# A change to a kernel

A Trainium2 kernel in raw Bass. Each change is traced through the code before it is run; then its result is given, and at the end why.

## The inputs

From the reference program:

~~~python
D_MODEL = 1024
BATCH = 1
SEQ = 512
DEPTH = 1
DEC_BATCH = 1
DEC_SEQ = 64
PAST_LEN = 256
CHUNK = 64
Q_BLOCK = 128
EPS = 1e-5
CONV_CH = 512
CONV_WIDTH = 31
MLA_HEADS = 8
Q_LORA = 384
KV_LORA = 256
QK_NOPE = 64
QK_ROPE = 32
V_HEAD = 64
ROPE_BASE = 10000.0
MLA_SCALE = (QK_NOPE + QK_ROPE) ** -0.5
MEM_TOKENS = 256
MEM_HEADS = 4
MEM_HEAD_DIM = 128
MEM_SCALE = MEM_HEAD_DIM ** -0.5
N_BRANCH = 3
N_GROUPS = 4
EXPERTS_PER_GROUP = 8
TOP_K = 2
D_EXPERT = 256
DEEPNORM_ALPHA = (2.0 * DEPTH) ** 0.25
DEEPNORM_BETA = (8.0 * DEPTH) ** -0.25
IN_GLU = 2 * CONV_CH
IN_QDOWN = Q_LORA
IN_KVDOWN = KV_LORA + QK_ROPE
IN_MEMQ = MEM_HEADS * MEM_HEAD_DIM
IN_GATE = N_BRANCH * D_MODEL
D_IN = IN_GLU + IN_QDOWN + IN_KVDOWN + IN_MEMQ + IN_GATE
SPLIT_POINTS = (IN_GLU, IN_GLU + IN_QDOWN, IN_GLU + IN_QDOWN + IN_KVDOWN, IN_GLU + IN_QDOWN + IN_KVDOWN + IN_MEMQ)
kernel_name = 'hybrid_conv_mla_memx_hmoe_stream'
~~~

The reference program's inputs, by name, type and shape:

~~~text
x_prompt: float32 [1, 512, 1024]
x_sample: float32 [1, 64, 1024]
cache_conv: float32 [1, 1, 30, 512]
cache_mla_latent: float32 [1, 1, 256, 256]
cache_mla_krope: float32 [1, 1, 256, 32]
cache_mem_k: float32 [1, 1, 256, 4, 128]
cache_mem_v: float32 [1, 1, 256, 4, 128]
mem_prompt: float32 [1, 256, 1024]
w_in: float32 [1, 1024, 5280]
b_gate: float32 [1, 3072]
w_dw: float32 [1, 31, 512]
b_dw: float32 [1, 512]
g_cn: float32 [1, 512]
b_cn: float32 [1, 512]
w_co: float32 [1, 512, 1024]
g_qa: float32 [1, 384]
w_uq: float32 [1, 384, 768]
g_kva: float32 [1, 256]
w_uk: float32 [1, 256, 8, 64]
w_uv: float32 [1, 256, 8, 64]
w_mo: float32 [1, 512, 1024]
w_mem_k: float32 [1, 1024, 512]
w_mem_v: float32 [1, 1024, 512]
w_mem_o: float32 [1, 512, 1024]
w_out: float32 [1, 1024, 1024]
g_ln1: float32 [1, 1024]
b_ln1: float32 [1, 1024]
w_group: float32 [1, 1024, 4]
b_group: float32 [1, 4]
w_router: float32 [1, 1024, 32]
b_router: float32 [1, 32]
w_e1: float32 [1, 4, 8, 1024, 256]
w_e3: float32 [1, 4, 8, 1024, 256]
w_e2: float32 [1, 4, 8, 256, 1024]
g_ln2: float32 [1, 1024]
b_ln2: float32 [1, 1024]
~~~

## The kernel

This version passes the check below. Parts that the changes do not touch are left out, as marked.

~~~python
from contextlib import ExitStack
import numpy as np
import concourse.bass as bass
from concourse import mybir
F32 = mybir.dt.float32
F32R = mybir.dt.float32r
BF16 = mybir.dt.bfloat16
I32 = mybir.dt.int32
ALU = mybir.AluOpType
ACT = mybir.ActivationFunctionType
AX = mybir.AxisListType
D = 1024
TP, TS = 512, 64
T = TP + TS
HT = T // 2
PAST = 256
# ... lines 17 to 20 left out
QK = NOPE + ROPE
QL, KVL = 384, 256
KEYS = TP + PAST + TS
MH, MD, MT = 4, 128, 256
EPS = 1e-5
ALPHA = 2.0 ** 0.25
NG, NE_G, FE = 4, 8, 256
NE = NG * NE_G
KT = D // 128
CAP = 128
NB = 7
NR = 5
NCH = -(-T // CAP)
HALF = CAP // 2
TILES = [(i * 128, 128) for i in range(4)] + [(TP, TS)]
NT = len(TILES)
OUT_ORDER = (0, 4, 1, 2, 3)
OUT_AT = {tt: n for n, tt in enumerate(OUT_ORDER)}
N_PLAIN = 2
K_PARTS = 6
SKIP = 1 << 14
CHUNK = 64
MASK_ROWS = 4
SEG = 64
NSEG = T // SEG
PSEG = TP // SEG
GLU_A = (5 * SEG, 4 * SEG)
JOBS = []
for _c in range(4):
# ... lines 50 to 56 stand in the diff
JOB = {n: i for i, n in enumerate(JOBS)}
PAIR = {n: i % 4 for i, n in enumerate(JOBS)}
# ... lines 59 to 65 stand in the diff
ITEMS = []
for _c in range(4):
    ITEMS += [(f"glu_b{_c}", 1024, f"glu_b{_c}"), (f"glu_a{_c}", 1024, f"glu_a{_c}")]
ITEMS += [(n, 256 if n == "kr" else 1024, n) for n in ("q0", "q1", "q2", "kv0", "kv1", "kr", "mq0", "mq1", "mq2", "mq3")]
ITEMS += [(f"mk{i}", 1024, f"mk{i}") for i in range(4)] + [(f"mv_{i}", 1024, "mv1") for i in range(4)]
ITEMS += [("uq0", 768, "un1"), ("uq1", 768, "un3"), ("uq2", 768, "ur1"), ("uk", 1024, "uk3"), ("uv", 1024, "uv6")]
for _j in range(8):
    _order = ("g0", "g1", "comx", "g2", "xo") if _j else ("g0", "g1", "g2", "comx", "xo")
    ITEMS += [(f"{_n}_{_j}", 512 if _n == "xo" else 1024, {"comx": "ym", "xo": "yx"}.get(_n, _n) + f"_{_j}") for _n in _order]
# ... lines 75 to 80 stand in the diff
assert all(W_BUF[n] == n % 2 for n in W_BUF if n > SP_AT["mv_3"])
CONV_STEPS = [("glu_a0", None, 0), ("glu_b1", None, 0), ("glu_a1", 0, 4), ("glu_b2", None, 7), ("glu_a2", 1, 5), ("glu_b3", None, 7),
              ("glu_a3", 2, 5), ("q0", None, 7), ("q1", 3, 5)] + [(n, None, 7) for n in ("q2", "kv0", "kv1", "mq0", "mq1", "mq2", "mq3")]
MEM_UNITS = [("mem", i, h) for i in range(NT) for h in range(MH)]
MLA_UNITS = [("mla", i, h) for tiles in ((0, 3), (1, 2), (4,)) for p in range(0, NH, 2) for i in tiles for h in (p, p + 1)]
S_BANK = (0, 1, 6, 7)
LEAD = 4
N_FIXED = 6
N_RANK = NE - N_FIXED
RANK_UNITS = ([[(r, 0, 128)] for r in (0, 1)] + [[(r, 32, 96), (r + 22, 0, 32)] for r in (2, 3)] +
              [[(r + 6, 0, HALF), (r, HALF, HALF)] for r in range(4, 10)] +
              [[(r + 2 * n, 96 - 32 * n, 32) for n in range(4)] for r in (16, 17)])
UNIT_ORDER = (2, 3, 4, 5, 0, 6, 7, 8, 10, 1, 11, 9)
STREAM = [("expert", e) for e in range(N_FIXED)]
STAGES = [(i, [(2 * i, 0, HALF), (2 * i + 1, HALF, HALF)]) for i in range(N_FIXED // 2)]
for _n in UNIT_ORDER:
    STAGES += [(N_FIXED // 2 + _n, [(len(STREAM) + i, r0, nr) for i, (_, r0, nr) in enumerate(RANK_UNITS[_n])])]
    STREAM += [("rank", r) for r, _, _ in RANK_UNITS[_n]]
NS = len(STAGES)
NCOL = NS + NS % 2
N_LATE = 3
PAIRED = (0, 1, 3)
N_OUT = NS - N_LATE
N_FIX_COL = N_FIXED // 2
LAST_OF_4 = max(s for s in range(NE) if s % NB == 4)
HALVED = [s + NB for s, _, _ in STAGES[0][1]]
LAST = [s for s, _, _ in STAGES[NS - 1][1]]
STAGE_OF = {s: u for u, (_, members) in enumerate(STAGES) for s, _, _ in members}
assert len(STREAM) == NE and sorted(r for k, r in STREAM if k == "rank") == list(range(N_RANK))
def key_tiles(kind, i):
# ... lines 111 to 114 left out
    return [(4, TP, 128), (5, TP + 128, 128), (6, TP + PAST, TS)]
def program(nc, a, o):
    ctx = ExitStack()
    with ctx:
# ... lines 119 to 184 left out
        WH = nc.alloc_sbuf_tensor_at("w_hi", [128, 2, SLOT], F32R, offset=base + 4 * WHL)
# ... lines 186 to 191 left out
        MEM_HI = nc.alloc_sbuf_tensor_at("mem_hi", [128, KT, MT], F32R, offset=base + 4 * (BR + 2304))
        MEM_LO = nc.alloc_sbuf_tensor_at("mem_lo", [128, KT, MT], F32R, offset=base + 4 * (QGo + 1152))
# ... lines 194 to 198 left out
        QH, GH = QG[:, 0:4608], QG[:, 4608:14848]
        norms = QH[:, 0:1152].rearrange("p (n t) -> p n t", n=2)
        memT = QH[:, 1152:3200].rearrange("p (k m) -> p k m", k=KT)
# ... lines 202 to 206 left out
        mkT = GH[:, 2304:4352].rearrange("p (s h m) -> p s h m", s=2, h=MH)
        mv = GH[:, 4352:6400].rearrange("p (s k n) -> p s k n", s=2, k=2)
# ... lines 209 to 213 left out
        M_LO = nc.alloc_sbuf_tensor_at("merged_lo", [128, KT, T], F32R, offset=base + 4 * QGo)[:, :, 128:TP]
# ... lines 215 to 225 left out
        WF = region("proj_tmp", WFo, 8256)
        qd = WF[:, 0:1728].rearrange("p (c t) -> p c t", c=3)
        cos = WF[:, 1728:2304]
        sin = WF[:, 2304:2880]
        krot = WF[0:32, 2880:3712]
        rp = WF[:, 3712:5440].rearrange("p (n t) -> p n t", n=3)
        ck = WF[:, 5440:7104].rearrange("p (c t) -> p c t", c=2)
        cnorm = WF[:, 7104:8256].rearrange("p (n t) -> p n t", n=2)
# ... lines 234 to 273 left out
        in_mem = sem("in_mem")
        in_cache = sem("in_cache")
# ... lines 276 to 285 left out
        dve_chain = sem("dve_chain")
# ... lines 287 to 292 left out
        w_hi = sem("w_hi_done")
# ... lines 294 to 301 left out
        kr_read = sem("kr_read")
        lat_sum = sem("lat_sum")
        conv_sum = sem("conv_sum")
# ... lines 305 to 310 left out
        mem_out = sem("mem_out")
# ... lines 312 to 320 left out
        krot_ready = sem("krot_ready")
        mem_proj = sem("mem_proj")
        ur_raw = sem("ur_raw")
        ur_rot = sem("ur_rot")
        qk_ready = sem("qk_ready")
        kr_copied = sem("kr_copied")
# ... lines 327 to 393 left out
        def pair(name):
            p = PAIR[name]
            return PS[:, 2 * p:2 * p + 2, :]
        def half(name, s, m=128, n=HT):
            return PS[0:m, 2 * (PAIR[name]) + s, 0:n]
        def both(name, m=128, n=HT):
            return PS[0:m, 2 * (PAIR[name]):2 * (PAIR[name]) + 2, 0:n]
        def wait_job(eng, name):
            eng.wait_ge(job_done, JOB[name] + 1)
        def read_of(name):
            kind = name.rstrip("0123456789")
            i = int(name[len(kind):] or 0)
            if kind.endswith("_") and kind[0] in "gy":
                gates = {"g0_": 0, "g1_": 1, "g2_": 2}
                return (gate_sig, 3 * i + gates[kind] + 1) if kind in gates else (gate_mul, 3 * i + {"yc_": 0, "ym_": 1, "yx_": 2}[kind] + 1)
            return {
                "glu_b": (glu_sig, i + 1), "glu_a": (glu_raw, i + 1), "q": (lat_raw, i + 1), "kv": (lat_raw, i + 4),
                "kr": (kr_read, 1), "kr_sum": (kr_read, 2), "q_ss": (lat_std, 1), "kv_ss": (lat_std, 2), "mk": (mem_proj, i + 5),
                "mv": (mem_proj, i + 9), "mq": (mem_proj, i + 1), "conv_mean": (mean_read, 1), "conv_var": (conv_dev, 1),
                "un": (qk_ready, 2 * i + 2), "ur": (ur_raw, i + 1), "uk": (qk_ready, 2 * i + 10), "uv": (qk_ready, i + 17),
                "c": (ln1_res, OUT_AT.get(i, 0) + 1), "t": (x1T_ready, OUT_AT.get(i, 0) + 1), "l": (lg_ready, OUT_AT.get(i, 0) + 1),
            }[kind]
        def split(ap):
            return ap.rearrange("p (s t) -> p s t", s=2)
        def released(name):
            if name in SP_AT:
                return (w_lo, SP_AT[name] + 1)
            return (job_done, JOB[ITEMS[ITEM[name]][2]] + 1)
        def parts_read(name):
            if name[:3] == "mv_" and name != "mv_3":
                return (mv_used, int(name[3:]) + 1)
            return (job_done, JOB[ITEMS[ITEM[name]][2]] + 1)
        def w_high(n):
            return WH2[:, :] if W_BUF[n] == 2 else WH[:, W_BUF[n], :]
        def w_low(n):
            return WL2[:, :] if W_BUF[n] == 2 else WL[:, W_BUF[n], :]
        def w_item(name):
            return ring[:, ITEM[name] % RING, :]
        MEM_LAST, MLA_LAST = len(MEM_UNITS), len(MEM_UNITS) + len(MLA_UNITS)
        UNITS = MEM_UNITS + MLA_UNITS
        GROUPS = []
        for u in UNITS:
            if u[:2] not in GROUPS:
                GROUPS.append(u[:2])
        group_of = [GROUPS.index(u[:2]) for u in UNITS]
# ... lines 439 to 445 stand in the diff
            eng.wait_ge(w_hi, n + 1)
            if n >= 1:
                eng.wait_ge(w_lo, n)
            eng.tensor_tensor(w_low(n)[:, 0:size], ring[:, i % RING, 0:size], w_high(n)[:, 0:size].bitcast(F32),
                              ALU.subtract).then_inc(w_lo, 1)
        block = ctx.enter_context(nc.Block())
        @block.sync
        def _(sp):
            def src(name):
                for key in ("glu_b", "glu_a"):
                    if name.startswith(key):
                        return a["w_glu_t"][int(name[5:]) + 4 * (key == "glu_a")]
                if name[0] == "q":
                    return a["w_q_t"][int(name[1:])]
                if name == "kr":
                    return a["w_kr_t"]
                if name[:2] == "kv":
                    return a["w_kv_t"][int(name[2:])]
                if name[:2] == "mk":
                    return a["w_mk_t"][int(name[2:])]
                if name[:2] == "mv":
                    return a["w_mv_t"][int(name[3:])]
                if name[:2] == "mq":
                    return a["w_mq_t"][int(name[2:])]
                if name[:2] == "uq":
                    return a["w_uq_t"][int(name[2:])]
                if name == "uk":
                    return a["w_uk_t"]
                if name == "uv":
                    return a["w_uv_t"]
                j = int(name.split("_")[1])
# ... lines 477 to 497 left out
            for i, (name, n, _) in enumerate(ITEMS):
# ... lines 499 to 508 left out
                if name == "glu_a1":
                    sp.dma_start(memT, a["memT"]).then_inc(in_mem, 16)
                    sp.dma_start(cos, a["rope_cos"]).then_inc(in_mem, 16)
                    sp.dma_start(sin, a["rope_sin"]).then_inc(in_mem, 16)
                if name == "glu_a2":
                    sp.dma_start(krot[:, TP:TP + PAST], a["past_krope_T"]).then_inc(in_cache, 16)
                    for c in range(2):
                        sp.dma_start(ck[:, c, TP:TP + PAST], a["past_lat_T"][c]).then_inc(in_cache, 16)
                if name == "glu_a3":
                    sp.dma_start(mkT[:, 1], a["mem_k_T"]).then_inc(in_cache, 16)
                    sp.dma_start(mv[:, 1], a["cache_mem_v"]).then_inc(in_cache, 16)
# ... lines 520 to 522 left out
                if name == "uv":
                    sp.wait_ge(mem_out, 32)
# ... lines 525 to 527 left out
                    for dst, key, n in ((qh, "mask_q", T), (kh, "mask_k", KEYS)):
# ... lines 529 to 567 left out
            for u in range(NS + 1):
                if u < NS:
                    for s, _, _ in STAGES[u][1]:
# ... lines 571 to 583 left out
                if u >= 1:
                    for s, _, _ in STAGES[u - 1][1]:
# ... lines 586 to 630 left out
            sp.wait_ge(mem_out, 32)
            sp.wait_ge(out_sem, 16 * (NT + 1))
        @block.tensor
        def _(pe):
# ... lines 635 to 649 left out
            def product(name, it, xh, xl, nk, at=0, first=False, cols=(HT, HT)):
                n = SP_AT[it]
# ... lines 652 to 665 left out
            def total(name, nk, buf):
                begin(name)
                for k in range(nk):
                    for s in range(2):
                        mm = pe.matmul(half(name, s), ones[:, :], buf[:, k, HT * s:HT * s + HT],
                                       start=(k == 0), stop=(k == nk - 1))
                mm.then_inc(job_done, 1)
            def scores(n):
# ... lines 674 to 678 left out
                if kind == "mem":
                    mm = pe.matmul(out[:, 0:MT], memq[:, h, t0:t0 + nr], mkT[:, i // 4, h, :], start=True, stop=True)
# ... lines 681 to 684 left out
                else:
                    mm = pe.matmul(out[:, 0:PAST + TS], qh[0:QK, h, t0:t0 + nr], kh[0:QK, h, TP:KEYS], start=True, stop=True)
# ... lines 687 to 694 left out
            for kk in range(2):
                for s in range(2):
                    for q in range(4):
                        k = 2 * q + kk
                        mm = pe.matmul(PS[ROPE * q:ROPE * q + ROPE, 2 * (PAIR["kr"]) + s, 0:HT], w[:, k, :],
                                       x_raw[:, k, HT * s:HT * s + HT], start=(kk == 0), stop=(kk == 1))
            mm.then_inc(job_done, 1)
            for name in ("mq0", "mq1", "mq2", "mq3"):
# ... lines 703 to 706 left out
            pe.wait_ge(kr_read, 1)
            for s in range(2):
                mm = pe.matmul(half("kr_sum", s, ROPE), fold[:, :], rp[:, 2, HT * s:HT * s + HT], start=True, stop=True)
            mm.then_inc(job_done, 1)
            pe.wait_ge(lat_sum, 2)
            total("q_ss", 1, sq)
            total("kv_ss", 1, rp)
            for h in range(MH):
                n = SP_AT[f"mk{h}"]
                begin(f"mk{h}")
                pe.wait_ge(w_lo, n + 1)
                for k in range(KT):
                    for i, (w, x) in enumerate(((w_high(n), MEM_HI), (w_high(n), MEM_LO), (w_low(n), MEM_HI))):
                        mm = pe.matmul(half(f"mk{h}", 0, 128, MT), w[:, 128 * k:128 * k + 128], x[:, k, :],
# ... lines 721 to 724 left out
            for i in range(4):
                if i == 3:
                    pe.wait_ge(mem_proj, 8)
                    for n in range(LEAD):
                        scores(n)
                v = SP_AT[f"mv_{i}"]
                pe.wait_ge(w_lo, v + 1)
                for kk in range(2):
                    k = 2 * i + kk
                    for m in range(2):
                        for r, (x, w) in enumerate(((MEM_HI, w_high(v)), (MEM_HI, w_low(v)), (MEM_LO, w_high(v)))):
                            mm = pe.matmul(half(f"mv{m}", 0, 128, 512), x[:, k, 128 * m:128 * m + 128], w[:, 512 * kk:512 * kk + 512],
# ... lines 737 to 741 left out
            def turn(n):
# ... lines 743 to 748 left out
                for j, (_, c0, nk) in enumerate(kts):
# ... lines 750 to 752 left out
            def values(last):
# ... lines 754 to 756 left out
                units = (last,) if kind == "mem" else (last - 1, last)
                pe.wait_ge(pt_evac, last + 1)
                if h < len(units) and g >= 2:
                    pe.wait_ge(ot_evac, g - 1)
                kts = key_tiles(kind, i)
                w = MD // len(units)
                for j, (kt, _, nk) in enumerate(kts):
                    for r, n in enumerate(units):
                        hh = UNITS[n][2]
                        v = mv[0:nk, i // 4, kt, hh * w:(hh + 1) * w] if kind == "mem" else V[0:nk, kt, hh * w:(hh + 1) * w]
                        c = h // len(units)
                        mm = pe.matmul(PS[r * w:(r + 1) * w, 4 + g % 2, 128 * c:128 * c + nr], v,
                                       PT[kind][0:nk, n % 4, 128 * j:128 * j + nr], start=(j == 0), stop=(j == len(kts) - 1))
                        if j == len(kts) - 1:
                            mm.then_inc(pv_done, 1)
            def attend(first, end):
                for n in range(first + 3, end + 5):
                    if first + LEAD <= n < end:
                        scores(n)
                    if first <= n - 3 < end:
                        turn(n - 3)
                    if first <= n - 4 < end and (UNITS[n - 4][0] == "mem" or UNITS[n - 4][2] % 2):
                        values(n - 4)
            pe.wait_ge(mem_proj, 10)
            pe.wait_ge(in_cache, 80)
            attend(0, MEM_LAST)
            pe.wait_ge(ot_evac, N_MEM_G)
            pe.wait_ge(qn_ready, 3)
            for i in range(3):
# ... lines 786 to 798 stand in the diff
                    pe.wait_ge(qk_ready, 8 + 8)
                    pe.wait_ge(ur_rot, 2)
                    pe.wait_ge(kr_copied, 1)
                    pe.wait_ge(in_mask, 32)
                    for n in range(MEM_LAST, MEM_LAST + LEAD):
                        scores(n)
                begin(f"uv{kt}")
                nk = 128 if kt < 6 else TS
                for k in range(2):
                    mm = pe.matmul(half(f"uv{kt}", 0, nk, 512), ck[:, k, 128 * kt:128 * kt + nk], w[:, k, :],
                                   start=(k == 0), stop=(k == 1))
                mm.then_inc(job_done, 1)
            pe.wait_ge(conv_sum, 2)
            total("conv_var", 1, csq)
            pe.wait_ge(qk_ready, 8 + 8 + 7)
            pe.wait_ge(conv_dev, 1)
            attend(MEM_LAST, MLA_LAST)
            pe.wait_ge(ot_evac, N_G)
            for j in range(8):
                proj(f"g0_{j}")
                proj(f"g1_{j}")
                if j == 0:
                    proj("g2_0")
                pe.wait_ge(z_split, 4)
                product(f"yc_{j}", f"comx_{j}", BH["z"], BL["z"], 4)
                pe.wait_ge(om_split, NT)
                product(f"ym_{j}", f"comx_{j}", BH["om"], BL["om"], 4, at=512)
                if j > 0:
                    proj(f"g2_{j}")
                pe.wait_ge(ox_split, 4)
                product(f"yx_{j}", f"xo_{j}", BH["ox"], BL["ox"], 4)
            def out_proj(tt):
# ... lines 831 to 834 left out
                for k in range(KT):
# ... lines 836 to 845 left out
                    for n, (m, w) in enumerate(parts):
                        for s in range(2):
                            r0 = TS * s if nr == TS else 0
                            mm = pe.matmul(PS[r0:r0 + nr, 2 * (PAIR[f"c{tt}"]) + s, :], m, w[:, 512 * s:512 * s + 512],
# ... lines 850 to 853 left out
            def keep_warm(out, n):
                for _ in range(n):
                    pe.matmul(out[:, 0:KT * 36], ones[:, :], wr[:, :, :].rearrange("p k e -> p (k e)"), start=True, stop=True)
            def turn_x1(tt):
# ... lines 858 to 860 left out
                for k in range(KT):
                    mm = pe.transpose(PS[:, 2 * (PAIR[f"t{tt}"]) + k // 4, 128 * (k % 4):128 * (k % 4) + nr],
# ... lines 863 to 875 left out
            for name in JOBS[JOB["c0"]:]:
# ... lines 877 to 948 left out
            def hidden_step(u):
# ... lines 950 to 953 left out
                for k in range(KT):
                    if u == 0 and k == 4:
                        table()
                    for s, _, _ in members(u):
# ... lines 958 to 972 left out
            def result_step(u):
# ... lines 974 to 976 left out
                for s, _, _ in members(u):
# ... lines 978 to 1055 left out
        def _(act):
            chain = [0]
            def link(ins):
                chain[0] += 1
                ins.then_inc(act_chain, 1)
                act.wait_ge(act_chain, chain[0])
            parts = [0]
            def high_parts(upto):
                while parts[0] <= SP_AT[upto]:
# ... lines 1065 to 1070 left out
                    act.activation(w_high(n)[:, 0:size], ring[:, i % RING, 0:size], ACT.Copy).then_inc(w_hi, 1)
# ... lines 1072 to 1088 left out
            for i in range(2):
# ... lines 1090 to 1092 left out
                act.activation(rp[:, i, :], kvd[:, i, :], ACT.Square).then_inc(lat_sq, 1)
            act.wait_ge(const_ready, 4)
            wait_job(act, "kr")
            act.activation(split(rp[:, 2, :]), both("kr"), ACT.Copy).then_inc(kr_read, 1)
            act.wait_ge(in_mem, 48)
            link(act.activation(MEM_HI[:, :, :], memT, ACT.Copy))
            for h in range(MH):
                high_parts(("mq2", "mq3", "mk0", "mk1")[h])
                wait_job(act, f"mq{h}")
                act.activation(split(memq[:, h, :]), both(f"mq{h}"), ACT.Copy, scale=MD ** -0.5).then_inc(mem_proj, 1)
            high_parts("mk2")
            wait_job(act, "kr_sum")
            act.activation(split(rp[0:32, 2, :]), both("kr_sum", 32), ACT.Copy).then_inc(kr_read, 1)
            wait_job(act, "q_ss")
            act.activation(split(norms[:, 0, :]), both("q_ss"), ACT.Sqrt, bias=eps[:, :], scale=1.0 / QL).then_inc(lat_std, 1)
            wait_job(act, "kv_ss")
            act.activation(split(norms[:, 1, :]), both("kv_ss"), ACT.Sqrt, bias=eps[:, :], scale=1.0 / KVL).then_inc(lat_std, 1)
            act.activation(warm[:, :], eps[:, :], ACT.Exp)
            for h in range(MH):
                wait_job(act, f"mk{h}")
                act.activation(mkT[:, 0, h, :], half(f"mk{h}", 0, 128, MT), ACT.Copy).then_inc(mem_proj, 1)
                high_parts(("mk3", "mv_0", "mv_1", "mv_2")[h])
            high_parts("mv_3")
# ... lines 1116 to 1154 left out
            for m in range(2):
                wait_job(act, f"mv{m}")
                act.activation(mv[:, 0, m, :], half(f"mv{m}", 0, 128, 512), ACT.Copy).then_inc(mem_proj, 1)
# ... lines 1158 to 1160 left out
            act.wait_ge(mem_out, 32)
            act.wait_ge(qn_ready, 3)
            act.wait_ge(ck_ready, 2)
            act.wait_ge(krot_ready, 1)
            act.wait_ge(in_cache, 80)
            for i in range(4):
                wait_job(act, f"un{i}")
                for s in range(2):
                    act.activation(split(qh[0:64, 2 * i + s, :]), PS[64 * s:64 * s + 64, 2 * (PAIR[f"un{i}"]):2 * (PAIR[f"un{i}"]) + 2, 0:HT],
                                   ACT.Copy, scale=QK ** -0.5).then_inc(qk_ready, 1)
            for i in range(2):
                wait_job(act, f"ur{i}")
                act.activation(split(rp[:, 2 * i, :]), both(f"ur{i}"), ACT.Copy, scale=QK ** -0.5).then_inc(ur_raw, 1)
            for i in range(4):
                wait_job(act, f"uk{i}")
                for s in range(2):
                    act.activation(kh[0:64, 2 * i + s, :].rearrange("p (s t) -> p s t", s=2),
                                   PS[64 * s:64 * s + 64, 2 * (PAIR[f"uk{i}"]):2 * (PAIR[f"uk{i}"]) + 2, 0:416],
                                   ACT.Copy).then_inc(qk_ready, 1)
            for i in range(7):
                nk = 128 if i < 6 else TS
                wait_job(act, f"uv{i}")
                act.activation(V[0:nk, i, :], half(f"uv{i}", 0, nk, 512), ACT.Copy).then_inc(qk_ready, 1)
# ... lines 1184 to 1192 left out
            wait_job(act, "conv_var")
            act.activation(split(cnorm[:, 1, :]), both("conv_var"), ACT.Copy, scale=1.0 / CH).then_inc(conv_dev, 1)
# ... lines 1195 to 1197 left out
            act.activation(cnorm[:, 1, :], cnorm[:, 1, :], ACT.Sqrt, bias=eps[:, :]).then_inc(conv_dev, 1)
# ... lines 1199 to 1201 left out
            act.wait_ge(ur_rot, 2)
# ... lines 1203 to 1208 left out
            for j in range(8):
                for n in range(3):
                    high_parts((f"comx_{j}", f"g2_{j}", "xo_0" if j == 0 else f"g0_{j + 1}" if j < 7 else "xo_7")[n])
                    wait_job(act, f"g{n}_{j}")
                    if j >= 2:
                        act.wait_ge(merged_ready, j - 1)
                    act.activation(split(gate[:, j % 2, n, :]), both(f"g{n}_{j}"), ACT.Sigmoid,
# ... lines 1216 to 1223 left out
            for k in range(K_PARTS):
                act.wait_ge(merged_ready, k + 1)
                act.activation(M_HI[k][:, :], merged[:, k, 128:TP], ACT.Copy).then_inc(out_hi, 1)
# ... lines 1227 to 1316 left out
            for tt in range(NT):
                nr = TILES[tt][1]
                total, less_mean, var, std = (gm[0:nr, i, tt:tt + 1] for i in range(4))
                act.wait_ge(ln2_mean, tt + 1)
                act.activation(less_mean, total, ACT.Copy, scale=-1.0 / D).then_inc(ln2_var, 1)
# ... lines 1322 to 1326 left out
        def _(dve):
            chain = [0]
            def link(ins):
                chain[0] += 1
                ins.then_inc(dve_chain, 1)
                dve.wait_ge(dve_chain, chain[0])
            for k in range(KT):
                dve.wait_ge(x_hi, k + 1)
                dve.tensor_tensor(XL[:, k, :], x_raw[:, k, :], XH[:, k, :].bitcast(F32), ALU.subtract).then_inc(x_lo, 1)
            left = {}
            last = [None]
            def taps(n):
                for _ in range(n):
                    c = max(left, key=lambda c: (left[c] > 0, c != last[0], left[c]))
                    j = CW - left[c]
                    dst = zT[:, c, :].rearrange("p (s t) -> p s t", s=NSEG)
                    src = U[:, c, :, j:j + SEG]
                    if j == 0:
                        dve.wait_ge(u_ready, c + 1)
                        ins = dve.tensor_scalar(dst, src, wdw[:, c, 0:1], vec[:, 0, c:c + 1], ALU.mult, ALU.add)
                    else:
                        dve.wait_ge(tap_done[c], j)
                        ins = dve.scalar_tensor_tensor(dst, src, wdw[:, c, j:j + 1], dst, ALU.mult, ALU.add)
                    ins.then_inc(tap_done[c], 1)
                    left[c] -= 1
                    last[0] = c
            def glu_product(c):
                wait_job(dve, f"glu_a{c}")
                dve.wait_ge(glu_sig, c + 1)
                dve.wait_ge(const_ready, 4)
                for s, s0, ns in ((0, 0, 5), (1, 5, 4)):
                    ins = dve.tensor_tensor(U[:, c, s0:s0 + ns, PAD:PAD + SEG],
                                            half(f"glu_a{c}", s, 128, GLU_A[s]).rearrange("p (s t) -> p s t", s=ns),
                                            sq[:, c, SEG * s0:SEG * (s0 + ns)].rearrange("p (s t) -> p s t", s=ns), ALU.mult)
                ins.then_inc(glu_raw, 1)
            def segment_heads(c):
                dve.wait_ge(glu_raw, c + 1)
                dve.tensor_copy(U[:, c, 1:PSEG, 0:PAD], U[:, c, 0:PSEG - 1, SEG:SEG + PAD]).then_inc(u_ready, 1)
            for item, c, n in CONV_STEPS:
                if c == 0:
                    dve.wait_ge(in_small, 96)
                if c is not None:
                    glu_product(c)
                    taps(1 if c else 0)
                    segment_heads(c)
                    left[c] = CW
                low_part(dve, SP_AT[item])
                if item == "mq3":
                    dve.wait_ge(lat_sq, 5)
# ... lines 1376 to 1404 stand in the diff
                nk = sum(k[2] for k in key_tiles(kind, i))
                dve.wait_ge(score_done, n + 1)
                if n >= 8:
                    dve.wait_ge(exp_done, n - 7)
                dve.tensor_reduce(nb[0:nr, n % 8:n % 8 + 1], PS[0:nr, S_BANK[n % 4], 0:nk], AX.X, ALU.max, negate=True).then_inc(max_done, 1)
            def normalise(n):
                kind, i, h = UNITS[n]
                nr = TILES[i][1]
                nk = sum(k[2] for k in key_tiles(kind, i))
                dve.wait_ge(exp_done, n + 1)
                link(dve.reciprocal(rinv[0:nr, n % 8:n % 8 + 1], rs[0:nr, n % 8:n % 8 + 1]))
                dve.tensor_scalar(Pb[kind][0:nr, n % 4, 0:nk], Pb[kind][0:nr, n % 4, 0:nk], rinv[0:nr, n % 8:n % 8 + 1], None,
                                  ALU.mult).then_inc(p_norm, 1)
            def attend(first, end, between):
                for n in range(first, end + 1):
                    if n < end:
                        row_max(n)
                    if first <= n - 1 < end:
# ... lines 1423 to 1428 stand in the diff
            dve.tensor_copy(kh[64:96, :, :], krot.unsqueeze(1).to_broadcast([32, NH, KEYS])).then_inc(kr_copied, 1)
            taps(sum(left.values()))
            for c in range(4):
                dve.wait_ge(tap_done[c], CW)
            dve.tensor_tensor(cnorm[:, 0, :], zT[:, 0, :], zT[:, 1, :], ALU.add)
            link(dve.tensor_tensor(cnorm[:, 1, :], zT[:, 2, :], zT[:, 3, :], ALU.add))
# ... lines 1435 to 1440 stand in the diff
                link(dve.tensor_tensor(rp[:, 1, :], rp[:, 1, :], sin, ALU.mult))
# ... lines 1442 to 1449 stand in the diff
                    for c in range(4):
                        dve.tensor_tensor(zT[:, c, :], zT[:, c, :], cnorm[:, 0, :], ALU.subtract).then_inc(conv_cent, 1)
            def conv_squares(n):
                if n == 0:
                    dve.wait_ge(conv_sq, 4)
                    dve.tensor_tensor(csq[:, 0, :], csq[:, 0, :], csq[:, 1, :], ALU.add)
                    link(dve.tensor_tensor(csq[:, 2, :], csq[:, 2, :], csq[:, 3, :], ALU.add))
                    dve.tensor_tensor(csq[:, 0, :], csq[:, 0, :], csq[:, 2, :], ALU.add).then_inc(conv_sum, 1)
                if n == 3:
                    low_part(dve, SP_AT["g0_0"])
            attend(MEM_LAST, MLA_LAST, conv_squares)
            dve.wait_ge(conv_dev, 2)
            link(dve.reciprocal(cnorm[:, 1, :], cnorm[:, 1, :]))
            for c in range(4):
                dve.tensor_tensor(zT[:, c, :], zT[:, c, :], cnorm[:, 1, :], ALU.mult).then_inc(conv_norm, 1)
            for c in range(4):
                dve.wait_ge(z_hi, c + 1)
                dve.tensor_tensor(BL["z"][:, c, :], zT[:, c, :], BH["z"][:, c, :].bitcast(F32), ALU.subtract).then_inc(z_split, 1)
            for j in range(8):
                for n, name in enumerate(("yc", "ym", "yx")):
                    if name == "yx" and j < 7:
                        low_part(dve, SP_AT[f"g0_{j + 1}"])
                    wait_job(dve, f"{name}_{j}")
                    dve.wait_ge(gate_sig, 3 * j + n + 1)
                    dve.tensor_tensor(split(gate[:, j % 2, n, :]), split(gate[:, j % 2, n, :]), both(f"{name}_{j}"),
                                      ALU.mult).then_inc(gate_mul, 1)
            for k in range(K_PARTS):
                dve.wait_ge(out_hi, K_PARTS + k + 1)
                dve.tensor_tensor(M_LO[:, k, :], merged[:, k, 128:TP], M_HI[k][:, :].bitcast(F32), ALU.subtract).then_inc(out_lo, 1)
            for k in range(K_PARTS):
                dve.wait_ge(out_read, k + 1)
                dve.tensor_tensor(W_OUT_LO[:, k, :], w_out[:, k, :], W_OUT_HI[:, k, :].bitcast(F32), ALU.subtract).then_inc(out_lo, 1)
# ... lines 1482 to 1487 left out
            for n, tt in enumerate(OUT_ORDER):
# ... lines 1489 to 1491 left out
                if nr == TS:
                    for s in range(2):
                        cols = slice(512 * s, 512 * s + 512)
                        ins = dve.scalar_tensor_tensor(x1[0:nr, tt, cols], xtok[0:nr, n % 2, cols], ALPHA,
                                                       PS[TS * s:TS * s + TS, 2 * (PAIR[f"c{tt}"]) + s, :],
# ... lines 1497 to 1511 left out
                link(dve.scalar_tensor_tensor(x1[0:nr, tt, :], x1[0:nr, tt, :], mva[0:nr, n % 2, 0:1], lnbc[0:nr, 0, :],
                                              ALU.subtract, ALU.mult))
# ... lines 1514 to 1530 left out
            dve.tensor_tensor(g4[:, 0], lg[:, :, 0:NG], wide(gm[:, 0], NG), ALU.subtract).then_inc(route_dve, 1)
# ... lines 1532 to 1540 left out
            dve.tensor_tensor(gm[:, 4], gm[:, 2], gm[:, 1], ALU.subtract).then_inc(route_dve, 1)
# ... lines 1542 to 1599 left out
            dve.tensor_tensor(by_step[:, 2], by_step[:, 2], by_step[:, 1], ALU.subtract)
# ... lines 1601 to 1603 left out
            link(dve.scalar_tensor_tensor(base_of[:, N_FIXED:], by_step[:, 2], 0.5, by_step[:, 0], ALU.mult, ALU.subtract))
# ... lines 1605 to 1645 left out
            link(dve.tensor_tensor(w_rest[:, 0, :], flat(wsel[:, :, :]), w_split[:, 0, :], ALU.subtract))
            link(dve.tensor_copy(w_split[:, 1, :], w_rest[:, 0, :]))
            link(dve.tensor_tensor(w_split[:, 2, :], w_rest[:, 0, :], w_split[:, 1, :], ALU.subtract))
# ... lines 1649 to 1659 left out
            def result_step(u):
                dve.wait_ge(e_y, u + 1)
                col = STAGES[u][0]
                if u >= N_OUT:
                    n = u - N_OUT
                    for h in range(2):
                        cols = slice(512 * h, 512 * h + 512)
                        dve.wait_ge(late_rows, 2 * n + h + 1)
                        ins = dve.scalar_tensor_tensor(late_lo[n][:, cols], result_banks(u)[:, h, :], w_slot[:, col:col + 1],
                                                       late_hi[n][:, cols].bitcast(F32), ALU.mult, ALU.subtract)
# ... lines 1670 to 1765 left out
        def _(pool):
            chain = [0]
            def link(ins):
                chain[0] += 1
                ins.then_inc(pool_chain, 1)
                pool.wait_ge(pool_chain, chain[0])
# ... lines 1772 to 1775 left out
            def low_parts(upto):
                while parts[0] <= SP_AT[upto]:
                    if parts[0] not in LOW_BY_DVE:
                        low_part(pool, parts[0])
                    parts[0] += 1
            low_parts("glu_b0")
# ... lines 1782 to 1786 left out
            link(pool.tensor_tensor(fold[:, :], fold[:, :], ident[:, 64:96], ALU.add))
            pool.tensor_tensor(fold[:, :], fold[:, :], ident[:, 96:128], ALU.add).then_inc(fold_ready, 1)
            pool.wait_ge(fold_ready, 1)
            pool.memset(onesb[:, :], 1.0)
            link(pool.memset(tri[:, :], 1.0))
            pool.affine_select(out=tri[:, :], in_=tri[:, :], compare_op=ALU.is_gt, fill=0.0, base=0,
                               pattern=[[1, 128]], channel_multiplier=-1)
            for i in range(NE_G):
                pool.memset(desc[:, i:i + 1], float(NE_G - i))
            pool.iota(iota_i[:, :], pattern=[[1, NCH * NE]], base=0, channel_multiplier=0)
            pool.iota(icol_i[:, :], pattern=[[1, NCOL]], base=-(N_FIXED // 2), channel_multiplier=0)
            for e in range(N_FIXED):
                pool.memset(base_of[:, e:e + 1], float(e % 2))
                pool.memset(col_of[:, e:e + 1], float(e // 2 - N_FIXED // 2))
            pool.iota(rowid_i[:, 0, :], pattern=[[128, NT]], base=1, channel_multiplier=1)
            link(pool.iota(rowid_i[:, 1, :], pattern=[[128, NT]], base=T + 1, channel_multiplier=1))
            link(pool.tensor_copy(iota[:, :], iota_i[:, :]))
            pool.tensor_copy(icol[:, :], icol_i[:, :])
            by_c = iota_i[:, 0:CAP].rearrange("p (a b c two) -> p a b c two", a=4, b=8, c=2)
            pool.iota(by_c[:, :, :, :, 0], pattern=[[32, 4], [1, 8], [16, 2]], base=0, channel_multiplier=0)
            pool.iota(by_c[:, :, :, :, 1], pattern=[[32, 4], [-1, 8], [16, 2]], base=15, channel_multiplier=0)
            link(pool.iota(iota_i[:, CAP:CAP + NE], pattern=[[-1, NE]], base=NE - 1, channel_multiplier=0))
            pool.tensor_copy(irow[:, :], iota_i[:, 0:CAP])
            pool.tensor_copy(tie[:, :], iota_i[:, CAP:CAP + NE])
            link(pool.tensor_copy(rowid[:, :, :], rowid_i[:, :, :]))
            pool.tensor_scalar(part[:, :], rowid[:, 0, 0:1], -1.0, None, ALU.add)
            link(pool.iota(rowid_i[:, :, :], pattern=[[T, 2], [128, NT]], base=0, channel_multiplier=0))
            link(pool.memset(eps_2[:, :], EPS * (2 / ALPHA) ** 2))
            pool.tensor_copy(offset[:, :], rowid_i[:, :, :].rearrange("p c t -> p (c t)")).then_inc(route_const, 1)
# ... lines 1816 to 1833 stand in the diff
                pool.tensor_copy(hi, branch[name][:, c, t0:t0 + nr]).then_inc(branch_hi, 1)
                pool.wait_ge(branch_hi, high_count[0])
                pool.tensor_tensor(BL[name][:, c, t0:t0 + nr], branch[name][:, c, t0:t0 + nr], hi.bitcast(F32),
                                   ALU.subtract).then_inc(done, 1)
            high_count = [0]
            pool.wait_ge(qk_ready, 8 + 8 + 7)
            pool.wait_ge(kr_copied, 1)
            pool.wait_ge(ur_rot, 2)
            pool.wait_ge(lat_out, 64)
            pool.wait_ge(ot_evac, N_MEM_G)
            for c in range(4):
                split_branch("ox", c, 0, T, ox_split)
            for g in range(N_MEM_G, N_G):
                pool.wait_ge(ot_evac, g + 1)
                split_branch("om", slice(0, 4), *TILES[GROUPS[g][1]], om_split)
            for j in range(8):
                low_parts(f"xo_{j}")
                pool.wait_ge(gate_mul, 3 * j + 2)
                link(pool.tensor_tensor(gate[:, j % 2, 0, :], gate[:, j % 2, 0, :], gate[:, j % 2, 1, :], ALU.add))
                if j < 7:
                    low_parts(f"g1_{j + 1}")
                pool.wait_ge(gate_mul, 3 * j + 3)
                pool.tensor_tensor(merged[:, j, :], gate[:, j % 2, 0, :], gate[:, j % 2, 2, :], ALU.add).then_inc(merged_ready, 1)
            pool.wait_ge(in_ln, 32)
            pool.wait_ge(ln1_res, NT)
            pool.wait_ge(x1_ready, NT)
            for b in range(3):
                ins = pool.memset(xg[b], 0.0)
            link(ins)
# ... lines 1863 to 1904 left out
def lay_out(x):
# ... lines 1906 to 1916 left out
    r["memT"] = x["mem_prompt"][0].T.reshape(KT, 128, MT).transpose(1, 0, 2)
# ... lines 1918 to 1940 left out
    pos = np.concatenate([np.arange(TP), PAST + np.arange(TS)]).astype(np.float32)
    ang = (inv[:, None] * pos[None, :]).astype(np.float32)
    cos, sin = np.cos(ang).astype(np.float32), np.sin(ang).astype(np.float32)
    r["rope_cos"] = np.tile(cos, (8, 1))
    r["rope_sin"] = np.tile(np.concatenate([-sin, sin], 0), (4, 1))
    r["past_krope_T"] = x["cache_mla_krope"][0, 0].T
    r["past_lat_T"] = x["cache_mla_latent"][0, 0].T.reshape(2, 128, PAST)
    r["mem_k_T"] = x["cache_mem_k"][0, 0].transpose(2, 1, 0)
    r["cache_mem_v"] = x["cache_mem_v"][0, 0].reshape(2, 128, MH * MD).transpose(1, 0, 2)
    chunk = (np.arange(KEYS) // CHUNK)[None, :] - 2 * np.arange(MASK_ROWS)[:, None]
    r["mask_q"] = (chunk[:, :T] == 0).astype(np.float32)
    r["mask_k"] = np.where((chunk == 1) & (np.arange(KEYS) < TP), np.float32(-1e30), np.float32(0))
# ... lines 1953 to 1962 left out
OUTS = {"y_prompt": (TP, D), "y_sample": (TS, D), "conv_prompt_T": (128, 4, PAD), "conv_sample_T": (128, 4, PAD),
        "latent_T": (128, 2, T), "krope_T": (ROPE, T), "mem_k_T": (128, MH, MT), "mem_v": (128, 2, MH * MD)}
def kernel(**inputs):
# ... lines 1966 to 1983 left out
    mk = np.ascontiguousarray(g["mem_k_T"].transpose(2, 1, 0))
    mv = np.ascontiguousarray(g["mem_v"].transpose(1, 0, 2)).reshape(MT, MH, MD)
    return (g["y_prompt"][None], g["y_sample"][None], rows(g["conv_prompt_T"])[None, None], lat[None, None, :TP],
            kr[None, None, :TP], mk[None, None], mv[None, None], rows(g["conv_sample_T"])[None, None],
            lat[None, None, TP:], kr[None, None, TP:])
~~~

## The check

Each version is built for the chip and then run in the instruction-level simulator with its race detector on. The run must end, and the outputs must be finite and agree with the reference within bounds. A version can fail by a data race, a semaphore race, a deadlock, NaN or inf, wrong values, a read of memory that it has not written, or a refusal by the build. The simulator fills memory that was never written with NaN and refuses most reads of bytes that still belong to an earlier tile.

## Change 1, to the kernel above

~~~diff
--- before.py
+++ after.py
@@ -50,7 +50,7 @@
     JOBS += [f"glu_b{_c}", f"glu_a{_c}"]
 JOBS += ["q0", "q1", "q2", "kv0", "kv1", "kr", "mq0", "mq1", "mq2", "mq3",
          "kr_sum", "q_ss", "kv_ss", "mk0", "mk1", "mk2", "mk3", "mv0", "mv1"]
-JOBS += [f"un{i}" for i in range(4)] + ["ur0", "ur1", "conv_mean"] + [f"uk{i}" for i in range(4)] + [f"uv{i}" for i in range(7)] + ["conv_var"]
+JOBS += [f"un{i}" for i in range(4)] + ["ur0", "ur1"] + [f"uk{i}" for i in range(4)] + ["conv_mean"] + [f"uv{i}" for i in range(7)] + ["conv_var"]
 for _j in range(8):
     JOBS += [f"{_n}_{_j}" for _n in (("g0", "g1", "yc", "ym", "g2", "yx") if _j else ("g0", "g1", "g2", "yc", "ym", "yx"))]
 JOBS += ["c0", "c4", "c1", "t0", "c2", "l0", "t4", "t1", "c3", "l4", "l1", "t2", "l2", "t3", "l3"]
@@ -59,7 +59,7 @@
 BEFORE = {n: JOBS[i - 4] for i, n in enumerate(JOBS) if i >= 4}
 LATE = [f"uv{i}" for i in range(7)] + ["conv_var"]
 for _i, _n in enumerate(LATE):
-    PAIR[_n] = 1 + _i % 2
+    PAIR[_n] = 2 - _i % 2
     BEFORE[_n] = LATE[_i - 2] if _i >= 2 else next(n for n in reversed(JOBS[:JOB["uv0"]]) if PAIR[n] == PAIR[_n])
 RING = 3
 SLOT = 1024
@@ -75,6 +75,7 @@
 ITEM = {n: i for i, (n, _, _) in enumerate(ITEMS)}
 SPLIT = [n for n, _, _ in ITEMS if n != "kr" and n[0] != "u"]
 SP_AT = {n: i for i, n in enumerate(SPLIT)}
+MEM_WEIGHTS = [f"mk{i}" for i in range(4)] + [f"mv_{i}" for i in range(4)]
 W_BUF = {SP_AT["mk0"] + i: 2 - i % 3 for i in range(8)}
 W_BUF = {n: W_BUF.get(n, n % 2) for n in range(len(SPLIT))}
 W_PREV = {n: max((p for p in range(n) if W_BUF[p] == W_BUF[n]), default=None) for n in W_BUF}
@@ -439,7 +440,7 @@
         last_of_group = {g: max(n for n, x in enumerate(group_of) if x == g) for g in range(len(GROUPS))}
         N_G = len(GROUPS)
         N_MEM_G = NT
-        LOW_BY_DVE = [SP_AT[n] for n, _, _ in CONV_STEPS] + [SP_AT[f"g0_{j}"] for j in range(8)]
+        LOW_BY_DVE = [SP_AT[n] for n, _, _ in CONV_STEPS] + [SP_AT[n] for n in MEM_WEIGHTS] + [SP_AT[f"g0_{j}"] for j in range(8)]
         def low_part(eng, n):
             i = ITEM[SPLIT[n]]
             size = ITEMS[i][1]
@@ -786,13 +787,13 @@
                 w = item(f"uq{i}")[:, 0:768].rearrange("p (m k n) -> p m k n", m=2, k=3)
                 for m in range(2):
                     gemm(f"un{2 * i + m}" if i < 2 else f"ur{m}", w[:, m], on(qd), 3)
-            pe.wait_ge(conv_sum, 1)
-            total("conv_mean", 1, cnorm)
             pe.wait_ge(ck_ready, 2)
             pe.wait_ge(in_cache, 80)
             w = item("uk").rearrange("p (m k n) -> p m k n", m=4, k=2)
             for m in range(4):
                 gemm(f"uk{m}", w[:, m], lambda k, s: ck[:, k, 416 * s:416 * s + 416], 2, n=416)
+            pe.wait_ge(conv_sum, 1)
+            total("conv_mean", 1, cnorm)
             w = item("uv").rearrange("p (k n) -> p k n", k=2)
             for kt in range(7):
                 if kt == 2:
@@ -1376,29 +1377,32 @@
                     dve.tensor_tensor(rp[:, 0, :], rp[:, 0, :], rp[:, 1, :], ALU.add).then_inc(lat_sum, 1)
                     link(dve.tensor_tensor(sq[:, 0, :], sq[:, 0, :], sq[:, 1, :], ALU.add))
                     dve.tensor_tensor(sq[:, 0, :], sq[:, 0, :], sq[:, 2, :], ALU.add).then_inc(lat_sum, 1)
+                    link(dve.tensor_tensor(MEM_LO[:, :, :], memT, MEM_HI[:, :, :].bitcast(F32), ALU.subtract))
                 taps(n - 1 if c else n)
-            taps(19)
+            low_part(dve, SP_AT["mk0"])
+            taps(3)
+            low_part(dve, SP_AT["mk1"])
+            taps(4)
+            low_part(dve, SP_AT["mk2"])
+            taps(3)
             dve.wait_ge(lat_std, 1)
             link(dve.reciprocal(norms[:, 0, :], norms[:, 0, :]))
+            low_part(dve, SP_AT["mk3"])
             dve.wait_ge(lat_raw, 5)
             for i in range(3):
                 dve.scalar_tensor_tensor(qd[:, i, :], qd[:, i, :], gqa[:, i:i + 1], norms[:, 0, :], ALU.mult,
                                          ALU.mult).then_inc(qn_ready, 1)
+            low_part(dve, SP_AT["mv_0"])
+            low_part(dve, SP_AT["mv_1"])
             dve.wait_ge(lat_std, 2)
             link(dve.reciprocal(norms[:, 1, :], norms[:, 1, :]))
+            low_part(dve, SP_AT["mv_2"])
             for i in range(2):
                 dve.scalar_tensor_tensor(ck[:, i, 0:TP], kvd[:, i, 0:TP], gkva[:, i:i + 1], norms[:, 1, 0:TP], ALU.mult, ALU.mult)
                 dve.scalar_tensor_tensor(ck[:, i, TP + PAST:KEYS], kvd[:, i, TP:T], gkva[:, i:i + 1], norms[:, 1, TP:T],
                                          ALU.mult, ALU.mult).then_inc(ck_ready, 1)
+            low_part(dve, SP_AT["mv_3"])
             swap = list(range(16, 32)) + list(range(16))
-            dve.wait_ge(kr_read, 2)
-            dve.wait_ge(in_mem, 48)
-            wait_job(dve, "kv_ss")
-            link(dve.stream_shuffle(rp[0:32, 1, :], rp[0:32, 2, :], swap))
-            dve.tensor_tensor(rp[0:32, 2, :], rp[0:32, 2, :], cos[0:32, :], ALU.mult)
-            link(dve.tensor_tensor(rp[0:32, 1, :], rp[0:32, 1, :], sin[0:32, :], ALU.mult))
-            dve.tensor_tensor(krot[:, 0:TP], rp[0:32, 2, 0:TP], rp[0:32, 1, 0:TP], ALU.add)
-            dve.tensor_tensor(krot[:, TP + PAST:KEYS], rp[0:32, 2, TP:T], rp[0:32, 1, TP:T], ALU.add).then_inc(krot_ready, 1)
             def row_max(n):
                 kind, i, h = UNITS[n]
                 nr = TILES[i][1]
@@ -1423,6 +1427,15 @@
                         normalise(n - 1)
                     between(n - first)
             attend(0, MEM_LAST, lambda n: taps(n % 2))
+            dve.wait_ge(kr_read, 2)
+            dve.wait_ge(in_mem, 48)
+            wait_job(dve, "kv_ss")
+            link(dve.stream_shuffle(rp[0:32, 1, :], rp[0:32, 2, :], swap))
+            dve.tensor_tensor(rp[0:32, 2, :], rp[0:32, 2, :], cos[0:32, :], ALU.mult)
+            link(dve.tensor_tensor(rp[0:32, 1, :], rp[0:32, 1, :], sin[0:32, :], ALU.mult))
+            dve.tensor_tensor(krot[:, 0:TP], rp[0:32, 2, 0:TP], rp[0:32, 1, 0:TP], ALU.add)
+            dve.tensor_tensor(krot[:, TP + PAST:KEYS], rp[0:32, 2, TP:T], rp[0:32, 1, TP:T], ALU.add).then_inc(krot_ready, 1)
+            dve.wait_ge(krot_ready, 1)
             dve.wait_ge(pv_done, MEM_LAST)
             dve.wait_ge(mem_out, 32)
             dve.wait_ge(in_cache, 80)
@@ -1435,6 +1448,8 @@
             dve.tensor_tensor(cnorm[:, 0, :], cnorm[:, 0, :], cnorm[:, 1, :], ALU.add).then_inc(conv_sum, 1)
             for i in range(2):
                 dve.wait_ge(ur_raw, i + 1)
+                if i == 1:
+                    dve.wait_ge(ur_rot, 1)
                 raw = rp[:, 2 * i, :]
                 link(dve.stream_shuffle(rp[:, 1, :], raw, swap))
                 dve.tensor_tensor(raw, raw, cos, ALU.mult)
@@ -1442,8 +1457,7 @@
                 for q in range(4):
                     ins = dve.tensor_tensor(qh[64:96, 4 * i + q, :], raw[32 * q:32 * q + 32, :], rp[32 * q:32 * q + 32, 1, :], ALU.add)
                 ins.then_inc(ur_rot, 1)
-                if i == 0:
-                    dve.wait_ge(ur_rot, 1)
+                if i == 1:
                     wait_job(dve, "conv_mean")
                     dve.tensor_scalar(split(cnorm[:, 0, :]), both("conv_mean"), 1.0 / CH, None, ALU.mult).then_inc(mean_read, 1)
                     dve.wait_ge(mean_read, 1)
@@ -1816,18 +1830,15 @@
             pool.wait_ge(u_ready, 4)
             pool.dma_start(o["conv_prompt_T"], U[:, :, PSEG - 1, SEG:SEG + PAD]).then_inc(conv_out, 16)
             pool.dma_start(o["conv_sample_T"], U[:, :, PSEG, SEG:SEG + PAD]).then_inc(conv_out, 16)
-            pool.wait_ge(w_hi, SP_AT["mq2"] + 1)
-            link(pool.tensor_tensor(MEM_LO[:, :, :], memT, MEM_HI[:, :, :].bitcast(F32), ALU.subtract))
-            low_parts("mv_3")
             pool.wait_ge(ck_ready, 2)
             pool.dma_start(o["latent_T"][:, :, 0:TP], ck[:, :, 0:TP]).then_inc(lat_out, 16)
             pool.dma_start(o["latent_T"][:, :, TP:T], ck[:, :, TP + PAST:KEYS]).then_inc(lat_out, 16)
+            pool.wait_ge(mem_proj, 10)
+            pool.dma_start(o["mem_k_T"], mkT[:, 0]).then_inc(mem_out, 16)
+            pool.dma_start(o["mem_v"], mv[:, 0]).then_inc(mem_out, 16)
             pool.wait_ge(krot_ready, 1)
             pool.dma_start(o["krope_T"][:, 0:TP], krot[:, 0:TP]).then_inc(lat_out, 16)
             pool.dma_start(o["krope_T"][:, TP:T], krot[:, TP + PAST:KEYS]).then_inc(lat_out, 16)
-            pool.wait_ge(mem_proj, 10)
-            pool.dma_start(o["mem_k_T"], mkT[:, 0]).then_inc(mem_out, 16)
-            pool.dma_start(o["mem_v"], mv[:, 0]).then_inc(mem_out, 16)
             def split_branch(name, c, t0, nr, done):
                 high_count[0] += 1
                 hi = BH[name][:, c, t0:t0 + nr]
~~~

### Trace

1. Hunks in order.
- JOBS: "conv_mean" moves behind uk0..uk3, so PAIR and BEFORE change.
- LATE: the pairs of uv0..uv6 and conv_var swap between 1 and 2.
- MEM_WEIGHTS is new, and LOW_BY_DVE gains mk0..mk3 and mv_0..mv_3 (w_lo, WL, WL2).
- PE issues the conv_mean total after the uk gemms.
- DVE takes MEM_LO and eight low parts. taps(19) becomes 3+4+3, and the krot block leaves this place.
- krot is computed after attend(0, MEM_LAST), followed by a wait on krot_ready.
- The ur_rot wait moves to the head of trip i=1, and the conv_mean work moves to i=1.
- Pool loses MEM_LO and low_parts("mv_3"), and mem_out comes before the krope DMAs.

2. Job indices. glu takes 0..7, q0..mq3 8..17, kr_sum 18, q_ss 19, kv_ss 20, mk 21..24, mv 25..26, un 27..30, ur 31..32. New: uk 33..36, conv_mean 37, uv 38..44, conv_var 45. PE issues un, ur, uk, conv_mean, uv, conv_var, so `job_done` counts match JOB[name]+1. g0_0 stays at 46.

3. PSUM pairs. uk0..uk3 take pairs 1, 2, 3, 0, and conv_mean takes pair 1 with BEFORE = uk0, read at qk_ready 10. uv0 takes pair 2, whose last user is uk1 (qk_ready 12). uv1 takes pair 1, last used by conv_mean (mean_read 1). uv2 follows uv0, and uv6 is on pair 2. conv_var is on pair 1 behind uv5 (qk_ready 22). The body of begin is left out, but read_of has an entry for each of these.

4. Do the early MLA scores hit a bank still being read? S_BANK is 0, 1, 6, 7, which is pairs 0 and 3, held by uk3 and uk2. At kt == 2 PE waits `qk_ready, 8 + 8`, which covers all uk reads. Of the values banks 4 and 5, bank 4 was last used by uv6 and bank 5 by uk1, and `qk_ready, 8 + 8 + 7` covers both reads. No collision appears.

5. Is there a cycle around conv_mean? DVE increments conv_sum before its i loop. Trip i=0 needs ur_raw 1 and trip i=1 needs ur_raw 2 from ACT, which do not depend on conv_mean. PE's conv_mean needs conv_sum 1 and qk_ready 10, and ACT reaches uk0 after its ur copies. DVE then meets conv_mean and gives mean_read 1, which frees uv1. ur_rot 2 is given before that wait, so the kt == 2 wait is met. No cycle.

6. cnorm: DVE overwrites cnorm[:, 0] only after wait_job("conv_mean"), so PE has read it. The mean_read wait precedes the conv_cent subtractions. rp[:, 1] at i=1 is rewritten after `dve.wait_ge(ur_rot, 1)`, so the old ordering holds.

7. MEM_LO on DVE. Its bytes start at QGo+1152 for 2048 words, exactly memT, so it is an in-place fp32 subtract at equal positions. Who orders MEM_HI before it? The block sits in item "mq3" after `low_part(dve, SP_AT[item])`, which waits w_hi >= SP_AT["mq3"]+1 = 17. ACT raises mq2's and mq3's high parts only after link(MEM_HI), and it waited in_mem 48 before that. RAW and WAR both close. The operands are SBUF with equal start partitions, legal for DVE.

8. PE reads MEM_LO after w_lo >= 18 for mk0. DVE's link on MEM_LO finishes before the low part of mk0 is issued, so completion is ordered, not merely issue. The Trainium skill's VectorE page warns that DRAIN gives no same-engine visibility; here the semaphore carries it.

9. Low parts 17..24. W_BUF is 2,1,0,2,1,0,2,1. Could a WL buffer be overwritten under PE? low_part waits w_hi n+1, and the high part's reuse wait is in omitted lines of high_parts; parts_read names job_done mk0 for mk3 and mv_used 1 for mv_3. That low-side dependence is the same as Pool had, with a w_hi wait as strong.

10. Does the DVE order deadlock?
- mk0, mk1, mk2: ACT makes their high parts in its mq loop and directly after it, before kr_sum.
- lat_std 1: needs the q_ss job, which needs lat_sum 2, given in the mq3 step.
- mk3: its high part follows ACT's mk0 copy, and PE's mk0 needs w_lo 18, done.
- mv_0, mv_1, mv_2: these follow the mk1, mk2 and mk3 copies, whose low parts come earlier on DVE.
- mv_3: high waits mv_used 1. PE's mv_0 product needs w_lo 22, done.
The ring's released() is w_lo of earlier items, so SP also advances.

11. Is w_lo raised by two engines at once? Pool does index 0; 1..16 are CONV_STEPS; 17..24 are now DVE, and 25 (g0_0) is DVE. Pool's next call low_parts("xo_0") starts at 1 and skips all of those. Each increment waits w_lo n, so the chain is single-file.

12. Taps. The steps give 4+7+5+7+5+7+5+49 = 89; with 10 that is 99, and attend adds 10 (odd n of 0..20), 109 of 124. `taps(sum(left.values()))` takes 15. Before, it took 6, so taps ran up to that same place already.

13. krot after memory attention. Does ACT block on krot_ready before giving the exps? ACT's krot_ready wait follows mem_out 32. The memory exp loop stands in omitted lines, apparently before it, and SP and PE show no krot wait. mem_out now needs only ck_ready 2 and mem_proj 10, both given without krot.

14. krot inputs: rp[0:32, 2], cos and sin must survive the attention. cos and sin were live until ur anyway. ACT's next printed rp write is behind krot_ready. Whether Pb["mem"] or its transposes share rp's bytes is left out. The copy to kh is behind `dve.wait_ge(krot_ready, 1)`.

15. Earlier mem_out frees the mask DMA at "uv" before krot is computed. The mask goes into qh and kh, while krot uses only WF buffers. norms are read by then, since Pool passed ck_ready 2, and MEM_LO has been read once mem_proj is 10. The attention's mkT and mv were not guarded by krot before either. Pool's removed w_hi wait guarded only MEM_LO and the low parts; the later DMAs have their own waits, and lat_out still totals 64.

16. Weighing. No printed line yields a fault. The riskiest new access is the MEM_LO subtract on DVE, closed by the mq3 low part's w_hi wait. The remaining doubt is a hidden alias of rp slot 2 during memory attention. The forecast is a pass.

Verdict before the run: it passes the check (chance of passing: 86 in 100).

### Result

The version passed the check.

## Why change 1 passed

A near version failed with a data race:

~~~text
RaceCondition: Single-core race (core 0)
READ(proj_tmp_81) without proper synchronization with prior op WRITE(proj_tmp_81) which is DVE instruction #230, but this READ is only synchronized with DVE instructions through #229.
Prior Instruction I-7471 : DVE TensorTensor wait:S[dve_chain]>=26 out=[dt.float32@proj_tmp_81_set+2880:[[8256, 32], [1, 512]]] in=[dt.float32@proj_tmp_81_set+4864:[[8256, 32], [1, 512]], dt.float32@proj_tmp_81_set+4288:[[8256, 32], [1, 512]]] op=AluOpType.add 
[cut]
~~~

From that version to this one:

~~~diff
--- before.py
+++ after.py
@@ -1436,4 +1436,5 @@
             dve.tensor_tensor(krot[:, 0:TP], rp[0:32, 2, 0:TP], rp[0:32, 1, 0:TP], ALU.add)
             dve.tensor_tensor(krot[:, TP + PAST:KEYS], rp[0:32, 2, TP:T], rp[0:32, 1, TP:T], ALU.add).then_inc(krot_ready, 1)
+            dve.wait_ge(krot_ready, 1)
             dve.wait_ge(pv_done, MEM_LAST)
             dve.wait_ge(mem_out, 32)
~~~

The tightest place is the moved krot block. It now ends just before `dve.tensor_copy(kh[64:96, :, :], krot.unsqueeze(1)...)`, which reads both krot pieces on the same engine. `dve.wait_ge(krot_ready, 1)` keeps it right, because `krot_ready` is raised by the second, later krot add.

The near version lacks only that line. Its message names DVE #230, a TensorTensor add writing 512 columns at +2880 on 32 partitions. That is `krot[:, 0:TP]`, since krot begins at column 2880 of `proj_tmp`. The reader is not named; it is likely the copy to `kh`, ordered only through #229. The three waits left there are `pv_done`, `mem_out` and `in_cache`, and none follows from krot.

In the kernel before the change, Pool issued the `mem_out` DMAs after `pool.wait_ge(krot_ready, 1)`, so `dve.wait_ge(mem_out, 32)` carried the order. The `link` waits of the whole memory attention also lay between. The change removes both protections.

The rule is in the message, and the VectorE page agrees: DRAIN does not make a same-engine read-after-write safe. Stale krot on a chip was not run.

The MEM_LO subtract holds through the `w_hi` wait of mq3's low part and its own `link`.

The trace in hindsight. The forecast was right. Step 14 decided it, closing the copy to `kh` with `dve.wait_ge(krot_ready, 1)`, the very line whose absence fails. The recount agrees: `job_done` places, pairs, `w_lo` 18 and 22, taps 89, 99, 109 of 124, `lat_out` 64.

Step 15 saw that `mem_out` no longer waits for krot but did not connect this with the copy. Step 16 ranked MEM_LO as riskiest, while the near run shows the krot copy had the thinner cover.

Step 9 (reuse of the high and low buffers), step 13 ("apparently before it") and step 14 (an alias of rp) rested on left-out lines. The pass settles them for the simulator only.

To carry over. When a producer is moved next to its reader on the Vector engine, or DMAs whose semaphore the reader waits on are moved ahead of a wait for that producer, check that some remaining wait still follows from the producer's completion.
